# A change to a kernel

A Trainium2 kernel in raw Bass. Each change is traced through the code before it is run; then its result is given, and at the end why.

## The inputs

From the reference program:

~~~python
D_MODEL = 2048
BATCH = 1
SEQ = 256
DEPTH = 1
A_HEADS = 16
A_KV_HEADS = 4
A_HEAD_DIM = 64
A_GROUP = A_HEADS // A_KV_HEADS
WINDOW = 128
A_BLOCK = 128
A_Q_WIDTH = A_HEADS * A_HEAD_DIM
A_KV_WIDTH = A_KV_HEADS * A_HEAD_DIM
N_BUCKETS = 32
MAX_DISTANCE = 128
B_HEADS = 4
B_KEY_DIM = 128
B_VAL_DIM = 256
B_QK_WIDTH = B_HEADS * B_KEY_DIM
B_V_WIDTH = B_HEADS * B_VAL_DIM
B_GATE_RANK = 16
B_GATE_TAU = 16.0
B_CHUNK = 64
D_FF = -(-(8 * D_MODEL) // (3 * 256)) * 256
EPS = 1e-6
NEG_INF = -1e30
IN_SPLITS = (A_Q_WIDTH, A_KV_WIDTH, A_KV_WIDTH,
             B_QK_WIDTH, B_QK_WIDTH, B_V_WIDTH, B_GATE_RANK, B_V_WIDTH,
             D_MODEL, D_MODEL)
IN_WIDTH = sum(IN_SPLITS)
CHUNK = 64
Q_BLOCK = 128
CONV_WIDTH = 1024
CONV_K = 3
MLA_HEADS = 16
Q_LORA = 512
KV_LORA = 512
QK_NOPE = 128
QK_ROPE = 64
V_HEAD = 128
MLA_WIDTH = MLA_HEADS * V_HEAD
ROPE_THETA = 10000.0
MEM_TOKENS = 256
MEM_HEADS = 4
MEM_HEAD_DIM = 256
MEM_WIDTH = MEM_HEADS * MEM_HEAD_DIM
def setup_inputs(seed=0):
    out = dict(first_inputs(seed))
    for name, value in second_inputs(seed + 1).items():
        if name != "x":
            out[name + "_2"] = value
    return out
def setup_inputs(seed=0):
    import zlib
    import numpy as np
    out = dict(_drawn_inputs(seed))
    spreads = {}
    factors = {'norm_mix_g': 3.198,
     'sinks': 20.586,
     'b_gate': 3.283,
     'gla_norm_g': 7.158,
     'norm_ffn_g': 3.615,
     'norm_g_2': 4.453,
     'mla_q_norm_g_2': 39.067,
     'mla_kv_norm_g_2': 45.684,
     'mla_qn_nope_g_2': 40.134,
     'mla_qn_rope_g_2': 56.894,
     'mla_kn_nope_g_2': 42.416,
     'mla_kn_rope_g_2': 60.505,
     'mem_norm_g_2': 36.856,
     'mem_qn_g_2': 38.818,
     'mem_kn_g_2': 44.351}
    for name, (base, spread) in spreads.items():
        noise = np.random.default_rng([zlib.crc32(name.encode()), seed]).standard_normal(out[name].shape)
        drawn = base * np.exp(spread * noise) if base else spread * noise
        out[name] = __import__('jax').numpy.asarray(drawn.astype(out[name].dtype))
    for name, factor in factors.items():
        out[name] = (out[name] * factor).astype(out[name].dtype)
    return out
~~~

## The kernel

This version passes the check below. Parts that the changes do not touch are left out, as marked.

~~~python
from contextlib import ExitStack, contextmanager
import numpy as np
import concourse.bass as bass
from concourse import mybir
ALU = mybir.AluOpType
ACT = mybir.ActivationFunctionType
AX = mybir.AxisListType
F32 = mybir.dt.float32
F32R = mybir.dt.float32r
I32 = mybir.dt.int32
P = 128
S = 256
T = S // P
D = 2048
KT = D // P
CW = 512
NEG = -1e30
EPS = 1e-6
AH, AKV, AD = 16, 4, 64
AG = AH // AKV
BH, BK, BV = 4, 128, 256
# ... lines 22 to 46 left out
GAINS = (("norm_mix_g", 16), ("norm_ffn_g", 16), ("norm_g_2", 16), ("mem_norm_g_2", 16), ("mla_q_norm_g_2", 4),
# ... lines 48 to 55 left out
GRAN = 1024
RAW, SPL = 8, 4
BIASW = 384
BCOPY = 16
def shape_constants():
# ... lines 61 to 71 left out
    at, cols, o = {}, [], 0
    for name, a in parts.items():
        a = np.asarray(a, np.float32)
        at[name] = (o, a.shape[1])
# ... lines 76 to 89 left out
class Count:
    def __init__(self):
        self.n, self.i, self.stride = 0, None, 0
    def at(self, k=0):
        v = self.n + k
        return v if self.i is None else v + self.i * self.stride
    def next(self, by=1):
        self.n += by
        return self.at()
    def rounds(self, size, k=0):
        v = (self.n + k) // size
        return v if self.i is None else v + self.i * (self.stride // size)
    def slot(self, size, k=0):
        assert self.stride % size == 0
        return (self.n + k) % size
@contextmanager
def engine_loop(eng, n, counts):
    starts = {c: c.n for c in counts}
    with eng.Fori(0, n) as i:
        for c, by in counts.items():
            c.i, c.stride = i, by
        yield i
        for c, by in counts.items():
            assert c.n - starts[c] == by, (c.n - starts[c], by)
    for c, by in counts.items():
        c.i, c.stride, c.n = None, 0, starts[c] + n * by
# ... lines 116 to 118 left out
    eng.wait_ge(sem, value)
class Chunk:
    def __init__(self, name, x, x0, kts, per, w, weight, col, step=0):
        self.name, self.x, self.x0, self.kts, self.per, self.w = name, x, x0, kts, per, w
        self.stacked = name in STACKED
# ... lines 124 to 129 stand in the diff
    def pairs(name, x, x0, kts, weight, col, n=D // CW):
        return (name, n // 2, [Chunk(name, x, x0, kts, 2, CW, weight, col + k * CW, 2 * CW) for k in range(2)])
    out = []
    out += [one("qa", "A", 0, KT, "w_in", C1["qa"]), one("qa", "A", 0, KT, "w_in", C1["qa"] + CW)]
    out += [one("kva", "A", 0, KT, "w_in", C1["ka"])]
    out += [one("qb", "A", 0, KT, "w_in", C1["qb"]), one("kb", "A", 0, KT, "w_in", C1["kb"])]
    out += [one("vb", "A", 0, KT, "w_in", C1["vb"] + k * CW) for k in range(2)]
    out += [one("ob", "A", 0, KT, "w_in", C1["ob"] + k * CW) for k in range(2)]
    out += [one("glow", "A", 0, KT, "w_in", C1["glow"], w=RANK, per=16)]
    for ks in ((0, 1, 2), (3,)):
        out += [one("gate_a", "A", 0, KT, "w_in", C1["ga"] + k * CW) for k in ks]
        out += [one("proj_a", "B", 0, 8, "w_proj_a", k * CW) for k in ks]
# ... lines 142 to 180 left out
def build(nc, ap, out, scratch):
    SEG = segments()
    ALL = [(c, k) for _, n, cs in SEG for k in range(n) for c in cs]
    with ExitStack() as ctx:
        def sb(name, shape, dt=F32):
            return ctx.enter_context(nc.sbuf_tensor(name, shape, dt))
        def sem(name):
            return ctx.enter_context(nc.semaphore(name))
        raw = sb("raw", [P, RAW, GRAN])
        w_hi = sb("w_hi", [P, SPL, GRAN], F32R)
        w_lo = sb("w_lo", [P, SPL, GRAN], F32R)
        w_hi32 = w_hi[:].bitcast(F32)
        XH = {n: sb(f"x_hi_{n}", [P, KT, S], F32R) for n in "AB"}
        XL = {n: sb(f"x_lo_{n}", [P, KT, S], F32R) for n in "AB"}
        xres = sb("xres", [P, T, D])
        stage = sb("stage", [P, 4, CW])
        work = sb("work", [P, 2048])
        etmp = sb("etmp", [P, T, CW])
# ... lines 199 to 205 left out
        sm = sb("sm", [P, 128])
# ... lines 207 to 209 left out
        ident = con("ident")
# ... lines 211 to 231 left out
        gtmp = work[:, 0:1024].rearrange("p (t n) -> p t n", t=T)
        bias_row = work[0:AH, 0:BIASW]
        onehot = work[0:NB, 512:512 + BIASW]
        rel_b = work[0:NB, 1024:1024 + AH]
        bmask = work[0:AH, 1536:1536 + BIASW]
# ... lines 237 to 242 stand in the diff
        mem_scores, mem_probs = area(38, 2), area(40, 2)
        memv = area(44, 8).rearrange("p (t n) -> p t n", t=T)
        cgt = area(0, 4).rearrange("p (t n) -> p t n", t=T)
        bgt = area(4, 4).rearrange("p (t n) -> p t n", t=T)
        vT = arena[:, 8 * 256:8 * 256 + 4 * (S + 2)].rearrange("p (k s) -> p k s", k=4)
        cvT = work[:, 0:1024], area(40, 4)
# ... lines 249 to 253 left out
        rot = work[:, 12 * DN:12 * DN + 256].rearrange("p (k h n) -> p k h n", k=4, h=2)
# ... lines 255 to 268 left out
        ezs = area(32, 4).rearrange("p (t n) -> p t n", t=T)
        eq_squares = area(0, 4).rearrange("p (t n) -> p t n", t=T)
        eqT = area(36, 2).rearrange("p (k s) -> p k s", k=2)
        grow_first, grow = arena[0:GAINS[0][1], 0:P], arena[0:NG - GAINS[0][1], P:2 * P]
        x_squared = area(24, 16).rearrange("p (k t n) -> p k t n", k=4, t=T)
# ... lines 274 to 280 stand in the diff
            return x[:, k] if len(x.shape) == 4 else x[:, :, k * CW:(k + 1) * CW]
        acc = [ctx.enter_context(nc.psum_tensor(f"acc{i}", [P, T, 512], F32)) for i in range(2)]
        bankt = ctx.enter_context(nc.psum_tensor("banks", [P, 4, 512], F32))
        landed = [sem(f"landed{i}") for i in range(RAW)]
        hi_done, lo_done = sem("hi_done"), sem("lo_done")
        w_used = sem("w_used")
        acc_free = [sem("acc_free0"), sem("acc_free1")]
        unit_src, unit_done, unit_free = sem("unit_src"), sem("unit_done"), sem("unit_free")
        act_req, act_done = sem("act_req"), sem("act_done")
        step = sem("step")
# ... lines 291 to 308 left out
        def _(sp):
            def x_quarter(k):
                sp.dma_start(cols(xres, k), cols(ap["x"].rearrange("(t p) n -> p t n", p=P), k)).then_inc(x_in[k], 16)
            def constants():
# ... lines 313 to 320 left out
                sp.dma_start(sinks[:], ap["sinks"].rearrange("(a n) -> a n", a=1).to_broadcast([P, AH])).then_inc(small_in, 16)
                sp.dma_start(rope_g[:, 0, :], ap["mla_qn_rope_g_2"].rearrange("(a n) -> a n", a=1).to_broadcast([P, DR])).then_inc(small_in, 16)
                sp.dma_start(rope_g[:, 1, :], ap["mla_kn_rope_g_2"].rearrange("(a n) -> a n", a=1).to_broadcast([P, DR])).then_inc(small_in, 16)
# ... lines 324 to 326 left out
            G = Count()
            for name, n, chunks in SEG:
# ... lines 329 to 348 left out
                if name == "kva":
                    sp.wait_ge(b_ready, 16)
                    for q in range(0, P, BCOPY):
                        shifted = bass.AP(scratch.tensor, P - 1 - q, [[BIASW, BCOPY], [P * (BIASW + 1), AH], [1, 2 * P]])
                        sp.dma_start(bias_t[q:q + BCOPY], shifted).then_inc(b_ready, 16)
            for k in range(3):
                sp.wait_ge(out_ready, k + 1)
                sp.dma_start(out.rearrange("(t p) n -> p t n", p=P)[:, :, k * CW:(k + 1) * CW],
                             xres[:, :, k * CW:(k + 1) * CW]).then_inc(stored, 16)
            for t in range(T):
                sp.wait_ge(out_ready, 4 + t)
                sp.dma_start(out[t * P:(t + 1) * P, 3 * CW:], xres[:, t, 3 * CW:]).then_inc(stored, 16)
            sp.wait_ge(stored, 16 * 5)
        @block.tensor
# ... lines 363 to 369 stand in the diff
                hi = w_hi[:, s, 0:per * w].rearrange("p (k n) -> p k n", k=per)
                lo = w_lo[:, s, 0:per * w].rearrange("p (k n) -> p k n", k=per)
                for k in range(per):
                    kt = g * per + k
                    for t in range(T):
                        xh = XH[c.x][:, c.x0 + kt, t * P:(t + 1) * P]
                        xl = XL[c.x][:, c.x0 + kt, t * P:(t + 1) * P]
                        o = acc[bank][:, t, 0:w]
                        mm(o, xh, hi[:, k, :], start=(kt == first_k), stop=False)
                        mm(o, xh, lo[:, k, :], start=False, stop=False)
                        last = mm(o, xl, hi[:, k, :], start=False, stop=(kt == (last_k or c.kts) - 1))
                last.then_inc(w_used, 1)
                G.n += 1
            def stacked(c):
                w = c.w
                o = acc[C.slot(2)][:, 0, 0:S]
                for g in range(c.grans):
                    pe.wait_ge(lo_done, G.at(1))
# ... lines 388 to 392 left out
                    last.then_inc(w_used, 1)
# ... lines 394 to 413 left out
            def one(name):
                chunk(next(c for c in singles if c.name == name))
# ... lines 416 to 438 left out
            def unit(fill, taken=False):
                pe.wait_ge(unit_src, U.at(1))
                if taken:
                    pe.wait_ge(unit_free, U.at())
                need(pe, unit_free, U.at(-3))
                u = U.slot(4)
                last = fill(bankt[:, u, :], stage[:, u, :])
                last.then_inc(unit_done, 1)
                U.n += 1
            def tr(o, i):
                return pe.transpose(o, i, ident[0:i.shape[0], 0:i.shape[0]])
            def turn_pair(b, s):
# ... lines 451 to 458 left out
            def next_one(name):
                return next(c for c in singles if c.name == name)
# ... lines 461 to 568 left out
            for h in range(BH):
# ... lines 570 to 582 left out
                def read_out(bk, s, h=h):
                    for t in range(T):
                        mm(bk[:, t * BV:(t + 1) * BV], att[:, t, :], vb[:, t, h * BV:(h + 1) * BV], start=(t == 0), stop=False,
                           skip_group_check=True)
# ... lines 587 to 597 left out
                unit(turn_pair)
            for nm in ("gate_a", "proj_a"):
                one(nm)
            run("gate_b")
            activations()
            product_and_turn("proj_b", merged1, "w_out")
            n, chunks = next((n, cc) for nm, n, cc in SEG if nm == "ffn_up")
# ... lines 605 to 622 stand in the diff
                need(pe, acc_free[C.slot(2)], C.rounds(2))
                for g in range(c.grans):
                    if g == at:
                        unit(turn_pair)
                        unit(turn_pair)
                    granule(c, g, C.slot(2))
# ... lines 629 to 635 stand in the diff
            FS = Count()
            def down_step(o, k, s, quarters, first, last):
                for t in range(T):
                    xh, xl = XH["B"][:, k, t * P:(t + 1) * P], XL["B"][:, k, t * P:(t + 1) * P]
                    for q in quarters:
                        hi, lo = w_hi[:, s, q * CW:(q + 1) * CW], w_lo[:, s, q * CW:(q + 1) * CW]
                        mm(o[q][t], xh, hi, start=first, stop=False)
                        mm(o[q][t], xh, lo, start=False, stop=False)
                        ins = mm(o[q][t], xl, hi, start=False, stop=last)
                return ins
            def down_pass(o, part):
                for j in range(FG):
# ... lines 648 to 653 left out
                    for k in range(2 if part and end else 4):
                        pe.wait_ge(lo_done, G.at(1))
                        down_step(o, b + k, G.slot(SPL), (0, 1), j == 0 and k == 0, end and k == 3).then_inc(w_used, 1)
                        G.n += 1
                if part:
                    pe.wait_ge(lo_done, G.at(2))
                    down_step(o, b + 2, G.slot(SPL), (0,), False, False)
                    down_step(o, b + 3, G.slot(SPL, 1), (0,), False, True).then_inc(part_done, 1)
                    for k in (2, 3):
                        down_step(o, b + k, G.slot(SPL), (1,), False, k == 3).then_inc(w_used, 1)
# ... lines 664 to 765 left out
            def mla_pair(ks, uq, ukv, *others, turn=False):
# ... lines 767 to 785 left out
                for h, t, o in sorted(both, key=lambda b: b[0]):
                    mm(o, qnT[:, h, t * P:(t + 1) * P], knT[:, h, 0:(t + 1) * P], start=(t == 0), stop=False,
                       skip_group_check=True)
                for h, t, o in both:
                    rows = slice(h * DR, (h + 1) * DR)
                    last = mm(o, qrT[rows, t * P:(t + 1) * P], krT[rows, 0:(t + 1) * P], start=False, stop=(t == T - 1),
                              skip_group_check=True)
# ... lines 793 to 827 left out
            first = c.grans - 2
# ... lines 829 to 832 left out
            for t in range(T):
                for g in range(2):
                    hi, lo = (w[:, G.slot(SPL, g), :].rearrange("p (k n) -> p k n", k=c.per) for w in (w_hi, w_lo))
                    for k in range(c.per):
                        kt = (first + g) * c.per + k
                        xh, xl = XH[c.x][:, kt, t * P:(t + 1) * P], XL[c.x][:, kt, t * P:(t + 1) * P]
# ... lines 839 to 843 left out
        class Walk:
# ... lines 845 to 848 left out
            def split_next(self, most=SPL):
                if self.next:
                    self.ahead(self.head(self.next - 1, None) - self.part)
                if self.next < len(ALL):
                    self.next, self.part = self.next + 1, 0
                    self.ahead(self.head(self.next - 1, most))
                else:
                    self.next += 1
# ... lines 857 to 868 left out
            def more(self):
                self.ahead(min(2, self.head(self.next - 1, None) - self.part))
            def background(self, n, begun=True, lead=0):
                first = self.next - 1 if begun else self.next
# ... lines 873 to 902 left out
            def bank(self, k=0):
                return bankt[:, self.U.slot(4, k), :]
            def slot(self, k=0):
                return stage[:, self.U.slot(4, k), :]
        @block.scalar
        def _(act):
# ... lines 909 to 914 left out
            def split(c):
# ... lines 916 to 918 left out
                if c.stacked:
                    hi = w_hi[:, s, 0:2 * n].rearrange("p (k d n) -> p k d n", d=2, n=c.w)[:, :, 0, :]
# ... lines 921 to 948 left out
            def skip_units(n):
                W.U.n += n
# ... lines 951 to 960 left out
            def evac_tanh(c):
                act.wait_ge(act_req, W.R.at(1))
                half_tanh(etmp[:], c).then_inc(act_done, 1)
# ... lines 964 to 966 left out
            def done_chunk(c=None):
                W.C.n += 1
                W.E.n += (c or ALL[W.next - 2][0]).grans
# ... lines 970 to 973 left out
            def gated(*into):
                for dst in into or (None,):
                    W.split_next()
                    if dst is None:
                        evac_tanh(ALL[W.next - 2][0])
                    else:
                        evac_gate(dst, ALL[W.next - 2][0])
                    done_chunk()
                    W.more()
            def softmax(heads, width, x=work):
                for h in range(heads):
                    act.wait_ge(act_req, W.R.at(1))
                    w, o = width(h)
                    act.activation(x[:, o:o + w], x[:, o:o + w], ACT.Exp, bias=sm[:, 16 + h:17 + h],
                                          accum_out=sm[:, 24 + h:25 + h]).then_inc(act_done, 1)
# ... lines 989 to 1016 left out
            act.dma_start(copies, bias_row.unsqueeze(1).to_broadcast([AH, BCOPY, BIASW])).then_inc(b_ready, 16)
# ... lines 1018 to 1026 left out
            for g in range(AKV):
                for b in range(T):
# ... lines 1029 to 1032 left out
                    act.wait_ge(act_req, W.R.at(1))
                    act.activation(sm[:, 32:36], sm[:, 28:32], ACT.Exp).then_inc(act_done, 1)
# ... lines 1035 to 1037 left out
                    if (g, b) == (AKV - 1, T - 1):
                        for k in range(2):
                            act.dma_start(w_up[k * RANK:(k + 1) * RANK, :], ap["w_gate_up"]).then_inc(gla_in, 16)
                        act.dma_start(b_gate, ap["b_gate"].rearrange("(a n) -> a n", a=1).to_broadcast([P, BH * BK])).then_inc(gla_in, 16)
                        act.dma_start(gla_g, ap["gla_norm_g"].rearrange("(a n) -> a n", a=1).to_broadcast([P, BV])).then_inc(gla_in, 16)
# ... lines 1043 to 1046 left out
                    act.wait_ge(act_req, W.R.at(1))
                    act.activation(XH["B"][:, 2 * g:2 * g + 2, b * P:(b + 1) * P],
                                   W.bank()[:, 0:S].rearrange("p (k s) -> p k s", k=2), ACT.Copy).then_inc(act_done, 1)
# ... lines 1050 to 1052 left out
            for t in range(T):
                act.wait_ge(act_req, W.R.at(1 + t))
                act.activation(gtmp[:, t, :], gtmp[:, t, :], ACT.Exp, scale=-1.0).then_inc(astep, 1)
            for t in range(T):
                act.wait_ge(astep, A.next())
                act.activation(gtmp[:, t, :], gtmp[:, t, :], ACT.Ln, bias=1.0).then_inc(act_done, 1)
                W.R.next()
            skip_units(T)
            for t in range(T):
                W.back(2)
                act.wait_ge(unit_done, W.U.at(1))
                act.wait_ge(act_req, W.R.at(1))
                act.activation(gtmp[:, 0, :], W.bank(), ACT.Exp, scale=1.0 / TAU)
                act.activation(gtmp[:, 1, :], W.bank(), ACT.Exp, scale=-1.0 / TAU).then_inc(act_done, 1)
# ... lines 1067 to 1069 left out
                act.wait_ge(act_req, W.R.at(1))
                act.activation(gtmp[:, 0, :], W.bank(), ACT.Exp, scale=1.0 / TAU).then_inc(act_done, 1)
# ... lines 1072 to 1077 left out
            act.wait_ge(act_req, W.R.at(1))
            act.activation(dec[:, 0:16], W.bank()[:, 0:16], ACT.Exp, scale=1.0 / TAU).then_inc(act_done, 1)
            W.R.next()
            skip_units(1)
            for h in range(BH):
                W.back(3)
                W.back(3)
                skip_units(3)
                act.wait_ge(unit_done, W.U.at(1))
                act.activation(etmp[:, 0, :], W.bank(), ACT.Square).then_inc(squares_done, 1)
                skip_units(1)
                if h == BH - 1:
                    W.ahead(2)
                split_unit("B", 8 + 2 * h)
            W.back_end()
            gated(cols(merged1, 3))
            plain()
            gated(*(cols(side1, k) for k in range(4)))
# ... lines 1096 to 1123 stand in the diff
            skip_units(2)
            plain()
            def hidden_split(j):
                act.wait_ge(act_req, W.R.at(1))
                if j == FG + 4:
                    act.dma_start(fin_g, ap["norm_final_g"].rearrange("(a n) -> a n", a=1).to_broadcast([P, D])).then_inc(fin_in, 16)
                b, o = 4 * (j % 2), 4 * (j % FG)
                for k in range(4):
                    ins = act.activation(XH["B"][:, b + k, :], ffT[:, o + k, :], ACT.Copy)
                ins.then_inc(act_done, 1)
# ... lines 1134 to 1161 left out
            for h2 in range(2):
                gated()
                W.split_next(SPL - 1)
                act.wait_ge(w_used, W.E.at(this().grans))
                act.activation(eq_squares, acc[W.C.slot(2)][:], ACT.Square).then_inc(squares_done, 1)
# ... lines 1167 to 1169 left out
                for hh in range(2):
# ... lines 1171 to 1178 left out
                    act.wait_ge(act_req, W.R.at(1))
# ... lines 1180 to 1183 left out
                    ins.then_inc(act_done, 1)
# ... lines 1185 to 1192 left out
            def conv_split(h):
                for p in range(2):
                    act.wait_ge(act_req, W.R.at(1))
                    kt = 4 * h + 2 * p
                    act.activation(XH["B"][:, kt:kt + 2, :].rearrange("p k s -> p (k s)"), cvT[h][:, p * 512:(p + 1) * 512],
                                   ACT.Copy).then_inc(act_done, 1)
# ... lines 1199 to 1230 left out
            def evac_unit(dst, n, scale=1.0):
                act.wait_ge(unit_done, W.U.at(1))
                act.activation(dst, W.bank()[:, 0:n], ACT.Copy, scale=scale).then_inc(unit_free, 1)
                W.U.n += 1
            def mla_pair(i, pr):
                uq, ukv = mla_cc[(0, 3, 7, 10)[pr]:][:2]
                W.background(1 + pr % 2, False, 2)
                act.wait_ge(w_used, W.E.next(uq.grans))
# ... lines 1239 to 1247 left out
                act.wait_ge(w_used, W.E.next(ukv.grans))
# ... lines 1249 to 1286 left out
        def _(dve):
# ... lines 1288 to 1290 left out
            SRC, REQ, SQ = Count(), Count(), Count()
# ... lines 1292 to 1308 left out
            TT, TS, STT, CP = dve.tensor_tensor, dve.tensor_scalar, dve.scalar_tensor_tensor, dve.tensor_copy
# ... lines 1310 to 1362 left out
            def ask_high():
                dve.sem_inc(act_req, 1)
                REQ.n += 1
            def low_part(dst, kt, gain=None, asked=False):
# ... lines 1367 to 1371 left out
                hi, lo = XH[dst], XL[dst]
# ... lines 1373 to 1436 left out
            def take_silu(dst, c=None):
                if c is None:
                    W.split_next()
                    c = this()
                a = ask_tanh(c)
                W.more()
                STT(dst, etmp[:], 1.0, a[:], ALU.add, ALU.mult).then_inc(acc_free[W.C.slot(2, -1)], 1)
                dve.wait_ge(acc_free[W.C.slot(2, -1)], W.C.rounds(2, 1))
# ... lines 1445 to 1469 left out
            def take(c):
# ... lines 1471 to 1473 left out
                into = places.pop(0)
# ... lines 1475 to 1503 left out
            first = GAINS[0][1]
# ... lines 1505 to 1592 left out
            for g in range(AKV):
                for b in range(T):
# ... lines 1595 to 1637 left out
                    more = 1 if (g, b) == (AKV - 1, T - 1) else 3
                    dve.sem_inc(unit_src, more)
# ... lines 1640 to 1650 left out
                    dve.wait_ge(act_done, W.R.next())
                    half = [x["B"][:, 2 * g:2 * g + 2, b * P:(b + 1) * P] for x in (XL, XH)]
                    TT(half[0], W.bank()[:, 0:S].rearrange("p (k s) -> p k s", k=2), half[1].bitcast(F32), ALU.subtract).then_inc(unit_free, 1)
# ... lines 1654 to 1659 left out
            for t in range(T):
                dve.wait_ge(unit_done, W.U.at(1))
                z = etmp[:, t, :]
                STT(z, W.bank(), r_one[:, t:t + 1], b_gate, ALU.mult, ALU.add).then_inc(unit_free, 1)
                dve.wait_ge(unit_free, W.U.next())
                TS(loga[:, t, :], z, 0.0, None, ALU.min).then_inc(step, 1)
                dve.wait_ge(step, V.next())
                STT(gtmp[:, t, :], loga[:, t, :], -2.0, z, ALU.mult, ALU.add).then_inc(step, 1)
                dve.wait_ge(step, V.next())
                dve.sem_inc(act_req, 1)
                REQ.n += 1
            for t in range(T):
                dve.wait_ge(act_done, W.R.next())
# ... lines 1673 to 1677 left out
            for t in range(T):
# ... lines 1679 to 1683 left out
                dve.sem_inc(act_req, 1)
                REQ.n += 1
                dve.wait_ge(act_done, W.R.next())
                STT(qb[:, t, :], qb[:, t, :], float(BK) ** -0.5, gtmp[:, 0, :], ALU.mult, ALU.mult).then_inc(unit_free, 1)
# ... lines 1688 to 1692 left out
                dve.sem_inc(act_req, 1)
                REQ.n += 1
                dve.wait_ge(act_done, W.R.next())
# ... lines 1696 to 1702 left out
                for dst in (qdT, kdT):
                    dve.wait_ge(unit_done, W.U.at(1))
                    CP(dst[:, :, t * P:(t + 1) * P], W.bank().rearrange("p (h s) -> p h s", h=BH)).then_inc(unit_free, 1)
# ... lines 1706 to 1710 left out
            dve.sem_inc(act_req, 1)
            REQ.n += 1
            dve.wait_ge(act_done, W.R.next())
# ... lines 1714 to 1720 left out
            for h in range(BH):
# ... lines 1722 to 1732 left out
                CP(state[:, 0, :], even[:, 0:BV]).then_inc(step, 1)
                dve.wait_ge(step, V.next())
                dve.wait_ge(unit_done, W.U.at(2))
                STT(state[:, 1, :], state[:, 0, :], dec[:, h * 4 + 1:h * 4 + 2], odd[:, 0:BV], ALU.mult, ALU.add).then_inc(step, 1)
                dve.wait_ge(step, V.next())
                STT(state[:, 2, :], state[:, 1, :], dec[:, h * 4 + 2:h * 4 + 3], even[:, BV:2 * BV], ALU.mult, ALU.add).then_inc(unit_free, 2)
# ... lines 1739 to 1743 left out
                dve.tensor_reduce(sm[:, 0:2], etmp[:, 0, :].rearrange("p (t n) -> p t n", t=T), AX.X, ALU.add).then_inc(step, 1)
# ... lines 1745 to 1753 left out
                more = 1 if h == BH - 1 else 4
                dve.sem_inc(unit_src, more)
# ... lines 1756 to 1763 left out
            take_times(cols(merged1, 3))
            for k in range(4):
                take_sigmoid()
            product_and_turn("A", merged1, side1)
            for k in range(4):
                take_add(cols(xres, k))
                turned_quarter("B", k, GCOL["norm_ffn_g"], meanwhile=lambda: row_part(xres, k))
# ... lines 1771 to 1816 stand in the diff
            c3 = TWO_PI - c1 - c2
            posf, ang, turns, tmp = sm[:, 0:2], turns_at[:, 0], turns_at[:, 1], turns_at[:, 2]
            CP(posf, posi[:]).then_inc(step, 1)
            dve.wait_ge(step, V.next())
            for t in range(T):
                TS(ang[:, t * 32:(t + 1) * 32], con("inv_freq"), posf[:, t:t + 1], None, ALU.mult).then_inc(step, 1)
                dve.wait_ge(step, V.next())
            csv = cs[:]
            for k, (shift, add) in enumerate(((0.0, 0.0), (0.25, TWO_PI / 4))):
                TS(turns, ang, 1.0 / TWO_PI, shift, ALU.mult, ALU.add).then_inc(step, 1)
                dve.wait_ge(step, V.next())
                TS(turns, turns, 12582912.0, -12582912.0, ALU.add, ALU.add).then_inc(step, 1)
                dve.wait_ge(step, V.next())
                STT(tmp, turns, -c1, ang, ALU.mult, ALU.add).then_inc(step, 1)
                dve.wait_ge(step, V.next())
                STT(tmp, turns, -c2, tmp, ALU.mult, ALU.add).then_inc(step, 1)
                dve.wait_ge(step, V.next())
                STT(tmp, turns, -c3, tmp, ALU.mult, ALU.add).then_inc(step, 1)
                dve.wait_ge(step, V.next())
                TS(tmp, tmp, add, 3.1415925, ALU.add, ALU.min).then_inc(step, 1)
                dve.wait_ge(step, V.next())
                ins = TS(csv[:, :, k, :], tmp.rearrange("p (t n) -> p t n", t=T), -3.1415925, None, ALU.max)
                if k == 0:
                    ins.then_inc(step, 1)
                    dve.wait_ge(step, V.next())
                    W.some(1)
            ins.then_inc(act_req, 1)
            dve.wait_ge(act_req, REQ.next())
            W.R.next()
# ... lines 1846 to 1852 stand in the diff
            ffn_pass(n - 2)
            W.some(1)
            row_end()
            CP(r_mem, sm[:, 2:4]).then_inc(step, 1)
            dve.wait_ge(step, V.next())
            TS(r_mem_half, r_mem, 0.5, None, ALU.mult).then_inc(step, 1)
# ... lines 1859 to 1865 stand in the diff
                        v = x[:, t, h * w:h * w + dim]
                        ins = ttr(etmp[:, t, h * dim:(h + 1) * dim], v, v, sm[:, t * n + h:t * n + h + 1])
                ins.then_inc(step, 1)
                dve.wait_ge(step, V.next())
            def turn_keys(j):
                for hh in range(2):
                    dve.wait_ge(unit_done, W.U.at(1))
                    b = W.bank()
                    for k in range(2):
                        g = GCOL["mem_kn_g_2"] + k
                        ins = TS(memkT[:, (2 * j + hh + 2) % EH, k, :], b[:, k * S:(k + 1) * S], gcol[:, g:g + 1], None, ALU.mult)
# ... lines 1877 to 1879 left out
            def stage_keys():
                head_norms(kx, 2, ED, ED)
                rsqrt(4, ED)
                for hh in range(2):
                    s = stage[:, W.U.slot(4, hh), :].rearrange("p (t n) -> p t n", t=T)
                    TS(s[:, 0, :], kx[:, 0, hh * ED:(hh + 1) * ED], sm[:, 4 + hh:5 + hh], None, ALU.mult)
                    TS(s[:, 1, :], kx[:, 1, hh * ED:(hh + 1) * ED], sm[:, 6 + hh:7 + hh], None, ALU.mult).then_inc(unit_src, 1)
# ... lines 1887 to 1893 left out
            def hidden_split(j, meanwhile=None):
                if j >= 2:
                    dve.wait_ge(w_used, W.G.at(-4))
# ... lines 1897 to 1899 left out
                dve.wait_ge(act_done, W.R.next())
# ... lines 1901 to 1906 left out
            def square_parts(k):
                g = fin_g[:, k * CW:(k + 1) * CW]
                for t in range(T):
                    v = xres[:, t, k * CW:(k + 1) * CW]
                    ttr(etmp[:, 0, :], v, v, sm[:, 4 + 4 * t + k:5 + 4 * t + k])
                    TT(etmp[:, 1, :], v, g, ALU.mult).then_inc(step, 1)
                    dve.wait_ge(step, V.next())
                    ttr(etmp[:, 0, :], etmp[:, 1, :], etmp[:, 1, :], sm[:, 12 + 4 * t + k:13 + 4 * t + k]).then_inc(step, 1)
                    dve.wait_ge(step, V.next())
            hidden_split(0)
            take_scaled(cols(memv, 1), r_mem_half)
            for j in range(1, FG):
                hidden_split(j)
                W.ahead(4)
            hidden_split(FG)
            W.split_next()
# ... lines 1923 to 1929 stand in the diff
                dve.sem_inc(unit_src, 1)
                SRC.n += 1
            for j in range(FG + 1, 2 * FG):
                if j == FG + 7:
                    dve.wait_ge(fin_in, 16)
# ... lines 1935 to 1938 left out
                        low_part("A", kt, GCOL["norm_final_g"] + kt)
                    activations()
                if j == FG + 9:
                    TT(fin_sq, fin_g[:, 2 * CW:], fin_g[:, 2 * CW:], ALU.mult).then_inc(step, 1)
                    dve.wait_ge(step, V.next())
# ... lines 1944 to 1950 stand in the diff
                    SRC.n += 1
                    ask_high()
            dve.wait_ge(part_done, 1)
            add_part(2)
            W.split_next()
            dve.wait_ge(w_used, W.E.next(FT))
# ... lines 1957 to 1975 left out
            TS(sm[:, 20:22], sm[:, 0:2], 1.0 / D, EPS, ALU.mult, ALU.add).then_inc(step, 1)
# ... lines 1977 to 1984 left out
            CP(r_final, sm[:, 4:6]).then_inc(step, 1)
# ... lines 1986 to 1988 left out
            TS(r_two_half, r_two, 0.5, None, ALU.mult).then_inc(step, 1)
# ... lines 1990 to 1992 left out
            TS(r_two_square_half, r_two_square, 0.5, None, ALU.mult).then_inc(step, 1)
            dve.wait_ge(step, V.next())
            for h2 in range(2):
# ... lines 1996 to 2008 left out
                TT(four[0], four[0], r_two_square.unsqueeze(2).to_broadcast([P, T, 2]), ALU.mult).then_inc(step, 1)
                dve.wait_ge(step, V.next())
                rsqrt(4, ED)
                TT(four[1], four[1], r_two.unsqueeze(2).to_broadcast([P, T, 2]), ALU.mult).then_inc(step, 1)
                dve.wait_ge(step, V.next())
                for hh in range(2):
# ... lines 2015 to 2019 left out
                    else:
                        ins.then_inc(acc_free[W.C.slot(2, -1)], 1)
                        dve.wait_ge(acc_free[W.C.slot(2, -1)], W.C.rounds(2, 1))
                W.background(2)
                W.back(3)
                for hh in range(2):
# ... lines 2026 to 2034 left out
                    dve.tensor_reduce(sm[:, 16:18], W.bank().rearrange("p (t k) -> p t k", t=T), AX.X, ALU.max, negate=True).then_inc(step, 1)
                    dve.wait_ge(step, V.next())
                    TS(sm[:, 16:18], sm[:, 16:18], float(ED) ** -0.5, None, ALU.mult).then_inc(act_req, 1)
                    dve.wait_ge(act_req, REQ.next())
                    dve.wait_ge(act_done, W.R.next())
# ... lines 2040 to 2048 left out
                    CP(mem_probs, W.bank()).then_inc(unit_free, 1)
# ... lines 2050 to 2075 left out
            def conv_split(h):
                for p in range(2):
                    y = cvT[h][:, p * 512:(p + 1) * 512]
                    dve.wait_ge(unit_done, W.U.at(1))
                    TT(y, W.bank(), y, ALU.mult).then_inc(act_req, 1)
                    dve.wait_ge(act_req, REQ.next())
                    dve.wait_ge(act_done, W.R.next())
# ... lines 2083 to 2315 left out
    given.update(const=CONST, onehot=ONEHOT, bias_mask=BIAS_MASK)
# ... lines 2317 to 2324 left out
~~~

## The check

Each version is built for the chip and then run in the instruction-level simulator with its race detector on. The run must end, and the outputs must be finite and agree with the reference within bounds. A version can fail by a data race, a semaphore race, a deadlock, NaN or inf, wrong values, a read of memory that it has not written, or a refusal by the build. The simulator fills memory that was never written with NaN and refuses most reads of bytes that still belong to an earlier tile.

## Change 1, to the kernel above

~~~diff
--- before.py
+++ after.py
@@ -124,6 +124,7 @@
         self.weight, self.col, self.step = weight, col, step
         self.grans = kts // per
 STACKED = ("glow", "kr")
+TURNED = ("ffn_gate", "ffn_up")
 def segments():
     def one(name, x, x0, kts, weight, col, w=CW, per=2):
         return (name, 1, [Chunk(name, x, x0, kts, per, w, weight, col)])
@@ -237,6 +238,8 @@
         merged1 = area(22, 16).rearrange("p (k t n) -> p k t n", k=4, t=T)
         side1 = area(0, 16).rearrange("p (k t n) -> p k t n", k=4, t=T)
         ffT = area(0, 44).rearrange("p (k s) -> p k s", s=S)
+        hid = work[:, 0:1024].rearrange("p (t n) -> p t n", t=T)
+        r_rows, ones, r_diag = work[:, 1024:1024 + S], work[:, 1280:1280 + P], work[:, 1408:1408 + S].rearrange("p (t n) -> p t n", t=T)
         fin_g = area(8, 8)
         memx = area(28, 16).rearrange("p (t n) -> p t n", t=T)
         memkT = work[:].rearrange("p (h k s) -> p h k s", h=EH, k=2)
@@ -274,7 +277,7 @@
         turns_at = area(52, 0.75).rearrange("p (k n) -> p k n", k=3)
         r_one, r_one_half = sm[:, 64:66], sm[:, 66:68]
         r_final, r_two_half = sm[:, 108:110], sm[:, 112:114]
-        r_half, r_square = sm[:, 114:116], sm[:, 116:118]
+        r_half, r_one_ffn = sm[:, 114:116], sm[:, 116:118]
         r_mem, r_mem_half = sm[:, 118:120], sm[:, 120:122]
         r_two, r_two_square, r_two_square_half = sm[:, 122:124], sm[:, 124:126], sm[:, 126:128]
         def cols(x, k):
@@ -363,7 +366,26 @@
         def _(pe):
             G, C, U, XS = Count(), Count(), Count(), Count()
             mm = pe.matmul
+            def turned_granule(c, g, bank):
+                pe.wait_ge(lo_done, G.at(1))
+                s = G.slot(SPL)
+                hi = w_hi[:, s, :].rearrange("p (k n) -> p k n", k=c.per)
+                lo = w_lo[:, s, :].rearrange("p (k n) -> p k n", k=c.per)
+                for k in range(c.per):
+                    kt = g * c.per + k
+                    xh, xl = XH[c.x][:, kt, :], XL[c.x][:, kt, :]
+                    for n in range(CW // P):
+                        o = acc[bank][:, n // 2, (n % 2) * S:(n % 2 + 1) * S]
+                        cols_n = slice(n * P, (n + 1) * P)
+                        mm(o, hi[:, k, cols_n], xh, start=(kt == 0 and n % 2 == 0), stop=False, skip_group_check=True)
+                        mm(o, hi[:, k, cols_n], xl, start=False, stop=False, skip_group_check=True)
+                        last = mm(o, lo[:, k, cols_n], xh, start=False, stop=(kt == c.kts - 1), skip_group_check=True)
+                last.then_inc(w_used, 1)
+                G.n += 1
             def granule(c, g, bank, first_k=0, last_k=None):
+                if c.name in TURNED:
+                    turned_granule(c, g, bank)
+                    return
                 pe.wait_ge(lo_done, G.at(1))
                 s = G.slot(SPL)
                 per, w = c.per, c.w
@@ -605,18 +627,21 @@
             for k in range(3):
                 with_turn(next_one("w_out"), cols(xres, k))
             with_turn(chunks[0], cols(xres, 3), (0, 2, 4, 6))
+            def factors(bk, s):
+                for t in range(T):
+                    last = mm(bk[:, t * P:(t + 1) * P], ones, r_diag[:, t, :], start=True, stop=True)
+                return last
+            unit(factors)
             chunk(chunks[1])
             def ffn_pair(mem=None):
                 chunk(chunks[0])
-                for _ in range(2):
-                    unit(turn_pair)
                 if mem is None:
                     chunk(chunks[1])
                 else:
                     with_turn(chunks[1], cols(memx, mem))
             for k in range(4):
                 ffn_pair(k)
-            with engine_loop(pe, (n - 5) // 2, {G: 32, C: 4, U: 4}):
+            with engine_loop(pe, (n - 5) // 2, {G: 32, C: 4}):
                 ffn_pair()
                 ffn_pair()
             def with_pairs(c, at):
@@ -629,7 +654,7 @@
                 C.n += 1
             for _ in range(4):
                 activations()
-            with_pairs(next_one("mem_k"), 2)
+            one("mem_k")
             with_pairs(next_one("mem_k"), 4)
             with_pairs(next_one("mem_v"), 4)
             one("mem_v")
@@ -1096,28 +1121,32 @@
             product_and_turn("A")
             act.dma_start(memx, ap["mem_2"].rearrange("(t p) n -> p t n", p=P)).then_inc(mem_in, 16)
             product_and_turn("B", GCOL["norm_ffn_g"])
-            def ffn_pass(units=2, mem=None):
-                gated()
-                skip_units(units)
+            def ffn_pass(mem=None):
+                W.split_next()
+                act.wait_ge(act_req, W.R.at(1))
+                act.activation(etmp[:], hid[:], ACT.Tanh).then_inc(act_done, 1)
+                W.R.n += 1
+                done_chunk()
+                W.more()
                 plain()
                 if mem is not None:
                     for kt in (4 * mem, 4 * mem + 2):
                         split_unit("A", kt, GCOL["mem_norm_g_2"] + kt)
             n = FF // CW
-            ffn_pass(0)
+            skip_units(1)
+            ffn_pass()
             W.some(1)
             act.wait_ge(act_req, W.R.at(1))
             act.activation(cs[:].rearrange("p t c n -> p (t c n)"), cs[:].rearrange("p t c n -> p (t c n)"), ACT.Sin).then_inc(act_done, 1)
             W.R.next()
             for k in range(4):
                 ffn_pass(mem=k)
-            with engine_loop(act, (n - 7) // 2, {W.G: 32, W.E: 32, W.C: 4, W.R: 2, W.U: 4}):
+            with engine_loop(act, (n - 7) // 2, {W.G: 32, W.E: 32, W.C: 4, W.R: 2}):
                 ffn_pass()
                 ffn_pass()
             W.next += 2 * (n - 9)
             ffn_pass()
             ffn_pass()
-            skip_units(2)
             plain()
             skip_units(2)
             plain()
@@ -1771,46 +1800,52 @@
             row_end()
             TS(r_half, sm[:, 2:4], 0.5, None, ALU.mult).then_inc(step, 1)
             dve.wait_ge(step, V.next())
-            TT(r_square, sm[:, 2:4], r_half, ALU.mult).then_inc(step, 1)
-            dve.wait_ge(step, V.next())
-            hid = work[:, 0:1024].rearrange("p (t n) -> p t n", t=T)
+            CP(r_one_ffn, sm[:, 2:4])
+            dve.memset(ones, 1.0)
+            for t in range(T):
+                ins = TS(r_diag[:, t, :], ident, r_half[:, t:t + 1], None, ALU.mult)
+            ins.then_inc(unit_src, 1)
+            dve.wait_ge(unit_src, SRC.next())
+            four_by = r_rows.unsqueeze(1).to_broadcast([P, 4, S])
+            hid4 = hid.rearrange("p t (k s) -> p (t k) s", s=S)
             gate_c, up_c = next(cc for nm, _, cc in SEG if nm == "ffn_up")
-            def take_hidden(i):
-                for p in range(2):
-                    dve.wait_ge(unit_done, W.U.at(1))
-                    CP(ffT[:, bass.ds(i * 4 + 2 * p, 2), :], W.bank().rearrange("p (k s) -> p k s", k=2)).then_inc(unit_free, 1)
-                    dve.wait_ge(unit_free, W.U.next())
-            def ffn_pass(i, first=False, mem=None):
+            def ffn_pass(i, mem=None):
                 if mem is not None:
                     for p in range(2):
                         dve.sem_inc(unit_src, 1)
                         SRC.n += 1
                 W.split_next()
-                take_silu(hid, gate_c)
+                dve.wait_ge(w_used, W.E.next(gate_c.grans))
+                a = acc[W.C.slot(2)]
+                W.C.next()
+                if i is None:
+                    dve.wait_ge(unit_done, W.U.at(1))
+                    CP(r_rows, W.bank()[:, 0:S]).then_inc(unit_free, 1)
+                    dve.wait_ge(unit_free, W.U.next())
+                TT(hid4, a[:].rearrange("p t (k s) -> p (t k) s", s=S), four_by, ALU.mult).then_inc(acc_free[W.C.slot(2, -1)], 1)
+                dve.wait_ge(acc_free[W.C.slot(2, -1)], W.C.rounds(2, 1))
+                ask_high()
                 if mem is not None:
                     for p in range(2):
                         ask_high()
-                if not first:
-                    take_hidden(i - 1)
+                W.more()
+                dve.wait_ge(act_done, W.R.next())
+                STT(hid, etmp[:], 1.0, hid, ALU.add, ALU.mult).then_inc(step, 1)
+                dve.wait_ge(step, V.next())
                 W.split_next()
                 dve.wait_ge(w_used, W.E.next(up_c.grans))
                 a = acc[W.C.slot(2)]
                 W.C.next()
-                for t in range(T):
-                    ins = STT(hid[:, t, :], a[:, t, :], r_square[:, t:t + 1], hid[:, t, :], ALU.mult, ALU.mult)
-                ins.then_inc(acc_free[W.C.slot(2, -1)], 1)
+                into = ffT[:, 0:4, :] if i is None else ffT[:, bass.ds(i * 4, 4), :]
+                TT(into, a[:].rearrange("p t (k s) -> p (t k) s", s=S), hid4, ALU.mult).then_inc(acc_free[W.C.slot(2, -1)], 1)
                 dve.wait_ge(acc_free[W.C.slot(2, -1)], W.C.rounds(2, 1))
                 if mem is not None:
                     for kt in (4 * mem, 4 * mem + 2):
                         low_part("A", kt, GCOL["mem_norm_g_2"] + kt, asked=True)
                     activations()
-                for p in range(2):
-                    CP(stage[:, W.U.slot(4, p), :].rearrange("p (t n) -> p t n", t=T), hid[:, :, p * 256:(p + 1) * 256]).then_inc(unit_src, 1)
-                    dve.wait_ge(unit_src, SRC.next())
-                if mem is not None:
                     row_part(memx, mem)
             n = FF // CW
-            ffn_pass(0, True)
+            ffn_pass(None)
             TWO_PI = 6.283185307179586
             c1 = 6.28125
             c2 = 2029 / 2 ** 20
@@ -1846,7 +1881,7 @@
             dve.wait_ge(mem_in, 16)
             for k in range(4):
                 ffn_pass(k + 1, mem=k)
-            with engine_loop(dve, (n - 7) // 2, {W.G: 32, W.E: 32, W.C: 4, W.U: 4, W.R: 2, SRC: 4, REQ: 2}) as i:
+            with engine_loop(dve, (n - 7) // 2, {W.G: 32, W.E: 32, W.C: 4, W.R: 2, REQ: 2}) as i:
                 ffn_pass(i * 2 + 5)
                 ffn_pass(i * 2 + 6)
             W.next += 2 * (n - 9)
@@ -1859,7 +1894,6 @@
             dve.wait_ge(step, V.next())
             ffn_pass(n - 1)
             W.more()
-            take_hidden(n - 1)
             def head_norms(x, n, dim, w):
                 for t in range(T):
                     for h in range(n):
@@ -1923,7 +1957,7 @@
             dve.wait_ge(w_used, W.E.next(FT))
             for t in range(T):
                 x = xres[:, t, 0:2 * CW].rearrange("p (q n) -> p q n", q=2)
-                ins = TT(x, bankt[:, 2 * t:2 * t + 2, :], x, ALU.add)
+                ins = STT(x, bankt[:, 2 * t:2 * t + 2, :], r_one_ffn[:, t:t + 1], x, ALU.mult, ALU.add)
             ins.then_inc(step, 1)
             dve.wait_ge(step, V.next())
             for p in range(4):
@@ -1944,7 +1978,10 @@
             def add_part(k):
                 a = acc[W.C.slot(2)]
                 W.C.next()
-                TT(cols(xres, k), a[:], cols(xres, k), ALU.add).then_inc(acc_free[W.C.slot(2, -1)], 1)
+                for t in range(T):
+                    v = xres[:, t, k * CW:(k + 1) * CW]
+                    ins = STT(v, a[:, t, :], r_one_ffn[:, t:t + 1], v, ALU.mult, ALU.add)
+                ins.then_inc(acc_free[W.C.slot(2, -1)], 1)
                 dve.wait_ge(acc_free[W.C.slot(2, -1)], W.C.rounds(2, 1))
                 for p in range(2):
                     dve.sem_inc(unit_src, 1)
~~~

### Trace

1. Hunks in order.
 - `TURNED` names two chunk kinds.
 - `hid` moves to the top, and `r_rows`, `ones`, `r_diag` are carved from `work` columns 1024:1280, 1280:1408, 1408:1664.
 - `r_square` (sm 116:118) becomes `r_one_ffn`.
 - `turned_granule` makes the weights stationary and x moving, into `acc`.
 - PE gains `unit(factors)` and loses two `turn_pair` units per pass, `U` in the loop, and the pair in the first `mem_k`.
 - ACT takes tanh from `hid` instead of `acc`, with unit skips adjusted.
 - DVE builds the diagonal, scales the gate by `r_rows`, writes `ffT` straight from `acc`, and drops `take_hidden`.
 - The down results are scaled by `r_one_ffn`.

2. Layout of `turned_granule`. The stationary operand is `hi[:, k, cols_n]` [128,128] and the moving operand is `xh` [128,256], so the output is [128 features, 256 tokens]. For n=0,1,2,3, `o` is bank 0 columns 0:256, bank 0 256:512, bank 1 0:256, bank 1 256:512. DVE reads `"p t (k s) -> p (t k) s"`, whose index is 2t+k = n. `ffT[:, 4i+n]` is then feature block 4i+n over tokens, which `hidden_split` copies as `ffT[:, o + k, :]`. The removed code filled blocks `i*4 + 2*p` upward by transpose. Same order.

3. Are the written-bits right with two groups in one bank? At kt=0, n=0, `start` clears bank 0 and writes 0:256. n=1 has start False, finds clear bits in 256:512, and overwrites; its second and third matmuls add. n=2 starts bank 1, and n=3 follows. At kt=1 to 15 nothing starts. This is the Trainium skill's PSUM idiom: `first_mm` only on the first matmul in that bank and quadrants, with groups on disjoint columns. All four quadrants are written. The three products hi·xh, hi·xl, lo·xh equal the old three. Both operands are F32R. Each output fits one bank.

4. `turned_granule` ignores `first_k` and `last_k`. The printed callers for FFN chunks pass the defaults or go through `chunk` and `with_turn`, whose bodies are left out. With default arguments kt runs 0..15 and `stop` falls at 15. `w_used` rises once per granule, as before.

5. Factors. `r_half` is waited on with `step` before the two `TS(r_diag[:, t, :], ident, r_half[:, t:t + 1] ...)`. The last one increments `unit_src`, and the FIFO Vector queue puts `memset(ones)` and the first TS before it. The `unit` method waits `unit_src` at U+1, then ones.T @ diag gives, in every partition, the token's r/2 in columns 0:128 (t=0) and 128:256 (t=1). The second `start=True` clears bits but not data, and nothing accumulates. Both operands are F32. DVE waits `unit_done`, copies the same slot to `r_rows`, and waits `unit_free`. `TT(hid4...)` follows that wait, so `r_rows` is complete.

6. Can the factor unit deadlock? DVE increments `unit_src` before it waits for the gate chunk's `w_used`. PE finishes gate chunk 0, then meets `unit(factors)`, then up chunk 0. DVE waits for `w_used` of the gate, then `unit_done`. No cycle. ACT matches with `skip_units(1)`.

7. Arithmetic. hid = g·r/2; ACT gives tanh(hid); `STT(hid, etmp, 1.0, hid, add, mult)` gives silu(g·r). Then `ffT` = silu·u, missing one r of the up side. The down product is linear per token, so `r_one_ffn[:, t:t+1]` on token partitions restores it. Quarters 0 and 1 get it in the `bankt` STT, and quarter 2 in `add_part(2)`. The call for quarter 3 is left out, but `add_part` itself is changed.

8. Counts on the passes. FF = 5632, n = 11. PE: 1 + 4 + 2·3 = 11 pairs. DVE: `None`, 1..4, loop i=0,1 giving 5,6,7,8, then 9, 10. ACT: 1 + 4 + 4 + 2. The last index writes `ffT` 40:44, in bounds. Loop strides: G 32, C 4, R 2 and REQ 2 (one `ask_high` and one `W.R.next()` per pass). No unit or source is counted inside, so dropping `U` and `SRC` satisfies the assertion in `engine_loop`.

9. Units on the mem passes. DVE adds two to `unit_src` at the start; PE's `with_turn(chunks[1], cols(memx, mem))` takes them; ACT's two `split_unit` calls and DVE's two `low_part` calls consume them. Nothing of the hidden turn stays: the two `unit(turn_pair)`, `take_hidden`, both stage copies, ACT's skips, the trailing `take_hidden(n - 1)` and the pair in the first `mem_k` leave together. The units removed are 22 and one is added, so later slots shift. The printed later users take `W.U.slot(4, k)`, which follows the count.

10. The request order. In a mem pass DVE raises `act_req` for tanh, then twice more, before waiting `act_done`. ACT waits R+1 for tanh, sets `W.R.n += 1`, runs `plain()`, then the splits. DVE's `W.more()` may need high parts that ACT makes after tanh, but the tanh request is already given. No cycle. `ask_high` is a bare `sem_inc`, which would not prove that `hid` has landed. The line before it, `dve.wait_ge(acc_free[...], W.C.rounds(2, 1))`, waits on the increment attached to that TT. Closed.

11. Reuse of `hid` and `etmp`. The next gate TT overwrites `hid` after tanh was waited for through `act_done`; the up TT's read was waited through `acc_free`. ACT's next write of `etmp` follows the next TT's completion, which on a FIFO engine is after the STT and after `row_part`.

12. Reuse of `work` 1024:1664. The printed owners are `rel_b` and `bmask` (early bias) and `memkT`, written by `turn_keys`, defined after the last FFN pass. Its first index is 2, that is columns 1024 on, and by then `r_rows` is dead. The bodies of `row_part` and `low_part` are left out; the printed norm helpers write `etmp`.

13. `ffT[:, 0:4]` is now written in pass 0 rather than pass 1. It lies over `side1`, last read by `product_and_turn("A", merged1, side1)` well before. `memx` at 28:44 is overwritten from pass 7, after its last use in pass 4 by `row_part(memx, 3)`. `r_one_ffn` must now live until the down pass; printed writers of `sm` in that span stay in 2:22 and 118:122.

14. Operand rules. Each TT and STT has one PSUM input and one SBUF input; the scalar is in SBUF. `four_by` is a zero-step read. `XH["B"]` is first overwritten by `hidden_split(0)` after DVE waited the last up chunk.

15. Weighing. No printed line breaks. The riskiest new access is ACT's read of `hid`, closed by the `acc_free` wait before `ask_high`; next comes the shared bank in `turned_granule`, closed by `start=(kt == 0 and n % 2 == 0)`. The remaining doubt is a left-out helper touching `work` 1024:1280 or sm 116:118. The forecast is a pass.

Verdict before the run: it passes the check (chance of passing: 84 in 100).

### Result

The version failed with a data race.

~~~text
RaceCondition: Single-core race (core 0)
READ(sm) without proper synchronization with prior op WRITE(sm) which is DVE instruction #788, but this READ is only synchronized with DVE instructions through #786.
Prior Instruction I-20105 : DVE TensorReduce out=[dt.float32@sm_set:[[128, 128], [1, 2]]] in=[dt.float32@sm_set+4:[[128, 128], [4, 2], [1, 4]]] op=AluOpType.add axis=AxisListType.X  update:S[step]++1
Current Instruction I-20107 : DVE TensorScalarPtr wait:S[step]>=179 out=[dt.float32@sm_set:[[128, 128], [1, 2]]] in=[dt.float32@sm_set:[[128, 128], [1, 2]], 0.00048828125, 0.000001] op0=AluOpType.mult reverse0=False op1=AluOpType.add reverse1=False apply_transpose=False is_tensor_scalar_addr=False is_scalar_tensor_tensor=False is_tensor_tensor_scan=False negate_second_output=False  update:S[step]++1
Prior Instruction Traceback:
  File 
~~~

## Trying a fix

The message says that a TensorScalarPtr on `sm[:, 0:2]` (mult 0.00048828125, add 0.000001) reads what the TensorReduce, DVE #788, wrote, while this read, with its wait `step >= 179`, is synchronized only through #786. The reduce does raise `step`, so the awaited number is too low. The pair likely stands in the left-out `row_end`; the traceback is cut. The change puts `STT(hid, ...).then_inc(step, 1)` and `dve.wait_ge(step, V.next())` into `ffn_pass`, and the engine loop over two such passes leaves `V` out of its counts. With n = 11 the loop runs twice: `step` rises by four, `V.n` by two, and `engine_loop` asserts only listed counts. Every later `step` wait is two short. A repair can give `V` stride 2 there, which corrects waits inside and after the loop. The printed PE and ACT loops show no such omission.

~~~diff
--- before.py
+++ after.py
@@ -1882,5 +1882,5 @@
             for k in range(4):
                 ffn_pass(k + 1, mem=k)
-            with engine_loop(dve, (n - 7) // 2, {W.G: 32, W.E: 32, W.C: 4, W.R: 2, REQ: 2}) as i:
+            with engine_loop(dve, (n - 7) // 2, {W.G: 32, W.E: 32, W.C: 4, W.R: 2, REQ: 2, V: 2}) as i:
                 ffn_pass(i * 2 + 5)
                 ffn_pass(i * 2 + 6)
~~~

Each of the two passes in the loop body adds one `step` increment and one `V.next()`, so the assertion wants exactly 2, and after two rounds `V.n` stands four higher, equal to the semaphore. The `row_end` wait then covers the reduce. The new risks are a left-out helper that also advances `V` in the loop, unlikely since the earlier kernel passed without it there, and a second fault after the FFN that this race hid. Chance of passing: 88 in 100.

The patched version passed the check.

The pass confirms the cause: with `V: 2` in the loop's counts the race is gone, and the assertion accepts exactly two, so no left-out helper advances `V` there. It does not show how a chip behaves, where the patched version was not run. The patch cures the fault, adds no semaphore operation and gives up no part of the change. No other printed loop needs the same mending.

## Why change 1 failed

The rule is that a read-after-write on the Vector engine itself needs a wait whose value covers its producer, or an explicit drain. The Trainium skill's VectorE page says that the DRAIN does not make such a read safe; it measured a `tensor_reduce` statistic read stale as the next instruction's scalar operand. Here the statistic is the tensor input, a pairing not in that measurement. The page also measured a stale tensor input, in a `tensor_copy` of the tail of a tile just written, so a stale read is possible here, though it was not measured. Before the change, the printed lines of the looped pass waited on no `step`.

The trace in hindsight. Step 8 went wrong. It listed "Loop strides: G 32, C 4, R 2 and REQ 2" and concluded that dropping `U` and `SRC` satisfies the assertion. It asked which counters had left the body, not which had entered. The assertion in `engine_loop` walks only `for c, by in counts.items()`, so an unlisted counter is never checked.

Step 7 had already cited the STT, yet no step followed its `.then_inc(step, 1)` and `dve.wait_ge(step, V.next())` through the loop. Comparing those two lines with the printed loop header, and with `v if self.i is None else v + self.i * self.stride`, would have shown the shortfall.

In the earlier kernel the printed path without `mem` took its waits on the Vector engine's own increments from `acc_free`, `unit_free` and `unit_src`, so `V` could be absent. Step 15 ranked left-out helpers as the remaining doubt, whereas the fault stood in printed lines. Step 13's range for the printed writers of `sm` was also too narrow: `posf` and `head_norms` write from column 0, which is harmless because `r_one_ffn` is at 116:118. Step 14 said that each TT and STT has one PSUM input, but `STT(hid, etmp[:], 1.0, hid, ALU.add, ALU.mult)` has two SBUF inputs; that is legal, and both start at partition 0. Step 12's list of printed owners of `work` was short as well: `rot` and the default `x=work` of `softmax` also name it, and their exact columns rest on left-out lines.

To carry over. When a change adds a semaphore increment or a counted wait to a body traced once and run several times, check that its counter is among the loop's strides, since an assertion over the listed counters cannot notice a missing one.
